# A change to a kernel

A Trainium2 kernel in Tile. Each change is traced through the code before it is run; then its result is given, and at the end why.

## The inputs

From the reference program:

~~~python
D_MODEL = 2048
BATCH = 1
SEQ = 512
DEPTH = 1
DEC_BATCH = 8
DEC_SEQ = 4
PAST_LEN = 2048
PAGE_SIZE = 128
N_META = 16
WINDOW = 128
BLOCK = 128
A_HEADS = 16
A_KV_HEADS = 4
A_GROUP = A_HEADS // A_KV_HEADS
A_HEAD_DIM = 64
A_ROT_DIM = A_HEAD_DIM // 4
A_ROPE_THETA = 500000.0
A_WIDTH = A_HEADS * A_HEAD_DIM
A_KV_WIDTH = A_KV_HEADS * A_HEAD_DIM
R_HEADS = 8
R_KEY_DIM = 128
R_VAL_DIM = 256
R_QK_WIDTH = R_HEADS * R_KEY_DIM
R_V_WIDTH = R_HEADS * R_VAL_DIM
R_ROPE_THETA = 10000.0
R_CHUNK = 128
EPS = 1e-6
GN_EPS = 1e-5
NEG_INF = -1e30
SPLITS = (A_WIDTH, A_KV_WIDTH, A_KV_WIDTH, A_WIDTH, R_QK_WIDTH, R_QK_WIDTH, R_V_WIDTH, R_V_WIDTH, D_MODEL, D_MODEL)
SPLIT_POINTS = tuple(int(s) for s in np.cumsum(SPLITS)[:-1])
IN_WIDTH = sum(SPLITS)
kernel_name = "hybrid_swa_sink_retention_meta_step"
_first_inputs = setup_inputs
_narrow_inputs = setup_inputs
~~~

The reference program's inputs, by name, type and shape:

~~~text
x_prompt: float32 [1, 512, 2048]
x_sample: float32 [8, 4, 2048]
cache_win_k: float32 [1, 8, 128, 4, 64]
cache_win_v: float32 [1, 8, 128, 4, 64]
state_ret: float32 [1, 8, 8, 128, 256]
meta_tokens: float32 [16, 2048]
norm_gain: float32 [1, 2048]
w_in: float32 [1, 2048, 12800]
q_norm_gain: float32 [1, 64]
k_norm_gain: float32 [1, 64]
attn_sinks: float32 [1, 16]
ret_gn_gain: float32 [1, 2048]
ret_gn_bias: float32 [1, 2048]
w_branch_attn: float32 [1, 1024, 2048]
w_branch_ret: float32 [1, 2048, 2048]
w_out: float32 [1, 2048, 2048]
~~~

## The kernel

This version passes the check below. Parts that the changes do not touch are left out, as marked.

~~~python
from contextlib import ExitStack
import numpy as np
import concourse.bass as bass
import concourse.tile as tile
from concourse import mybir
from concourse._compat import with_exitstack
F32 = mybir.dt.float32
F32R = mybir.dt.float32r
AF = mybir.ActivationFunctionType
ALU = mybir.AluOpType
AX = mybir.AxisListType
P = 128
D = 2048
NK = 16
SEQ = 512
NS = 32
NM = 16
TF = 560
TC = 544
NEG = -1e30
RH = 8
LG = np.log(1.0 - np.exp(np.linspace(np.log(1.0 / 32), np.log(1.0 / 512), RH))).astype(np.float32)
C_QA, C_KA, C_VA, C_ZA = 0, 1024, 1280, 1536
C_QR, C_KR, C_VR, C_ZR, C_GA, C_GR = 2560, 3584, 4608, 6656, 8704, 10752
def rope_angles(pos, rot, theta):
    half = rot // 2
    arg = np.float32(-np.log(theta) * 2.0) * np.arange(half, dtype=np.float32) / np.float32(rot)
    inv = np.exp(arg.astype(np.float64))
    ang = pos.astype(np.float32)[:, None] * inv.astype(np.float32)[None, :]
    a = ang.astype(np.float64)
    return np.cos(a).astype(np.float32), np.sin(a).astype(np.float32)
def shape_tables():
# ... lines 33 to 35 left out
    pos = np.concatenate([16 + np.arange(SEQ), 2048 + np.tile(np.arange(4), 8), np.arange(NM)])
# ... lines 37 to 77 left out
        for t1 in range(4):
# ... lines 79 to 90 left out
TABLES = shape_tables()
@with_exitstack
def hybrid_step(ctx: ExitStack, tc: tile.TileContext, A, O):
    nc = tc.nc
    NSLOT = 50
    NLATE = 27
    NRAW = 6
    NSPL = 6
    W_AHEAD = 3
    NACT = 4
    LAG = 2
    D2, D3, D4, DQ = 2, 4, 3, 5
    ctx.enter_context(tc.manual_schedule())
    const = ctx.enter_context(tc.tile_pool(name="const", bufs=1))
    slotp = ctx.enter_context(tc.tile_pool(name="slotp", bufs=NSLOT))
    spl = ctx.enter_context(tc.tile_pool(name="spl", bufs=NSPL))
    k4 = ctx.enter_context(tc.tile_pool(name="k4", bufs=NRAW))
    sm = ctx.enter_context(tc.tile_pool(name="sm", bufs=3))
    dram = ctx.enter_context(tc.tile_pool(name="dram", bufs=1, space=bass.MemoryType.DRAM))
    st_setup, st_att, st_ret = ExitStack(), ExitStack(), ExitStack()
    pmain = ctx.enter_context(tc.tile_pool(name="pmain", bufs=2, space=bass.MemoryType.PSUM))
    psetup = st_setup.enter_context(tc.tile_pool(name="psetup", bufs=4, space=bass.MemoryType.PSUM))
    att = st_att.enter_context(tc.tile_pool(name="att", bufs=1))
    pools = {}
    def slot(dt=F32, name="slot"):
        return slotp.tile([P, TF], dt, tag="slot", name=name)
    def t4(dt=F32, name="t4"):
        return k4.tile([P, 1024], dt, tag="k4", name=name)
    def psb(name="psb"):
        return pools["side"].tile([P, 512], F32, tag="ps", name=name)
    def psmain(name="pm"):
        return pmain.tile([P, 2, 512], F32, tag="pm", name=name)
    def cst(shape, name, src=None, dt=F32):
        t = const.tile(shape, dt, name=name)
        if src is not None:
            nc.sync.dma_start(t, src)
        return t
    def tr(out, in_, n=P):
        nc.tensor.transpose(out, in_, ident[:n, :n])
    def split(hi, lo, src, eng=nc.vector):
        nc.scalar.activation(out=hi, in_=src, func=AF.Copy)
        eng.tensor_tensor(out=lo, in0=src, in1=hi.bitcast(F32), op=ALU.subtract)
    def r3(ap, n):
        return ap.rearrange("p (a n) -> p a n", n=n)
    a_scr = dram.tile([8, P, TC], F32, name="a_scr")
    m_scr = dram.tile([NK, P, TC], F32, name="m_scr")
    g_scr = dram.tile([NK, P, TC], F32, name="g_scr")
    r_scr = dram.tile([NK, P, TC], F32, name="r_scr")
    s_scr = dram.tile([NK, P, TC], F32, name="s_scr")
# ... lines 140 to 144 left out
    xp = A["x_prompt"][0].rearrange("(i p) d -> i p d", p=P)
    def load_x(i, cs=range(4)):
        for c in cs:
            t = slot(name="xin")
            nc.sync.dma_start(t[:, :512], xp[i][:, c * 512:c * 512 + 512])
            xparts[i].append(t[:, :512])
    ident = const.tile([P, P], F32, name="ident")
    gains_r = const.tile([48, P], F32, name="gains_r")
    def load_ext():
        xparts[4] = []
        for c in range(2):
            t = t4(name="xext")
            cs = slice(c * 1024, c * 1024 + 1024)
            nc.sync.dma_start(t[0:NS], A["x_sample"].rearrange("b t d -> (b t) d")[:, cs])
            nc.sync.dma_start(t[NS:48], A["meta_tokens"][:, cs])
            xparts[4] += [t[:48, :512], t[:48, 512:1024]]
    def rsqrt(out, in_, scale, eps, n):
        p = in_.shape[0]
        nc.vector.tensor_scalar(out=out, in0=in_, scalar1=scale, scalar2=eps, op0=ALU.mult, op1=ALU.add)
        nc.gpsimd.tensor_tensor(out=out, in0=out, in1=nhalf[:p, :n], op=ALU.pow)
    gains = cst([P, 48], "gains")
    xrs = cst([P, 5], "xrs")
    def sq(i, c):
        n = P if i < 4 else 48
        junk = att.tile([P, 512], F32, name="xjunk", bufs=2)
        x = xparts[i][c]
        if c % 2 == 0:
            nc.scalar.activation(out=junk[:n, :512], in_=x, func=AF.Square, accum_out=ss[:n, i, c:c + 1])
        else:
            nc.vector.scalar_tensor_tensor(out=junk[:n, :512], in0=x, scalar=1.0, in1=x, op0=ALU.mult,
                                           op1=ALU.mult, accum_out=ss[:n, i, c:c + 1])
    def norm(i):
        n = P if i < 4 else 48
        r = xrs[:, i:i + 1]
        nc.vector.tensor_reduce(out=r, in_=ss[:, i], axis=AX.X, op=ALU.add)
        rsqrt(r, r, 1.0 / D, 1e-6, 1)
        for c in range(4):
            x = xparts[i][c]
            if c == 3:
                nc.scalar.activation(out=x, in_=x, func=AF.Copy, scale=r[:n])
            else:
                nc.vector.tensor_scalar(out=x, in0=x, scalar1=r[:n], scalar2=None, op0=ALU.mult)
    XH, XL = [], []
    def make_x(k, half):
# ... lines 189 to 191 left out
        px = psetup.tile([P, 512], F32, tag="px", name="px")
        c0, c1 = (0, 256) if half == 0 else (256, TF)
# ... lines 194 to 202 left out
    def start(j0, j1):
        load_x(0)
        nc.sync.dma_start(ident, A["c_ident"])
        for i, nm in enumerate(("norm_gain", "ret_gn_gain", "ret_gn_bias")):
            nc.sync.dma_start(gains_r[16 * i:16 * i + 16], A[nm].rearrange("o (k p) -> (o k) p", p=P))
        load_x(1)
        run_load(j0, 0)
        run_load(j0, 1)
        run_load(j1, 0)
        load_x(2)
        load_ext()
        load_x(3)
        run_load(j1, 1)
        for t, src in late_loads:
            nc.sync.dma_start(t, src)
        pg = psetup.tile([P, 512], F32, tag="px", name="pg")
        tr(pg[:, :48], gains_r, 48)
        nc.vector.tensor_copy(gains, pg[:, :48])
        for i in range(2):
            for c in range(4):
                sq(i, c)
            norm(i)
        for j in (j0, j1):
            j.cuts = ((0, 256), (256, TF))
        for k in range(3):
            make_x(k, 0)
        run_split(j0, 0)
        plan = {2: "20 21", 4: "22 23", 6: "n2", 9: "40 41", 10: "42 43", 11: "n4", 14: "30 31", 15: "32 33"}
        for k in range(NK):
            if k + 3 < NK:
                make_x(k + 3, 0)
            if k >= LAG:
                run_mm(j0, k - LAG, (0,))
            for o in plan.get(k, "").split():
                if o[0] == "n":
                    norm(int(o[1]))
                else:
                    sq(int(o[0]), int(o[1]))
            if k in (1, 5, 8):
                run_split(j0, {1: 1, 5: 2, 8: 3}[k])
            if k in (11, 13):
                run_split(j1, {11: 0, 13: 1}[k])
        norm(3)
        for k in range(NK - LAG, NK):
            run_mm(j0, k, (0,))
        for k in range(3):
            make_x(k, 1)
        j1.ahead = 8
        for k in range(j1.ahead):
            run_mm(j1, k, (0,))
        for k in range(NK):
            run_mm(j0, k, (1,))
            if k + 3 < NK:
                make_x(k + 3, 1)
            if k in (8, 13):
                run_split(j1, {8: 2, 13: 3}[k])
        st_setup.close()
        pools["side"] = ctx.enter_context(tc.tile_pool(name="pside", bufs=4, space=bass.MemoryType.PSUM))
        j0.evac(None)
    late_loads = []
    def lcst(shape, name, src, pool=const):
        t = pool.tile(shape, F32, name=name)
        late_loads.append((t, src))
        return t
# ... lines 267 to 269 left out
    qkg = att.tile([P, 2, 1, 64], F32, name="qkg")
# ... lines 271 to 273 left out
    sinkr = att.tile([P, 1], F32, name="sinkr")
    sel = lcst([16, P], "sel", A["c_sel"], pool=att)
    sinkc = lcst([16, 1], "sinkc", A["attn_sinks"].rearrange("o h -> h o"), pool=att)
    class Job:
        def __init__(self, w, c0, nk, rhs, n, evac, pre=None, need=None, kdone=None):
            self.w, self.c0, self.nk, self.rhs, self.n, self.evac = w, c0, nk, rhs, n, evac
            self.pre, self.need, self.kdone, self.cuts, self.ahead = pre, need, kdone, None, 0
            self.ps, self.raw = None, None
            self.nsteps = nk // 4
    class Pair:
        STEPS = ((1, 0, True), (6, 1, True), (5, 2, True), (7, 1, False), (2, 0, False), (4, 1, False), (3, 2, False))
        nsteps = 7
        count = [0]
        def __init__(self, w, c0, nk, rhs, n, evac, pre=None, need=None, func=AF.Copy):
            self.w, self.c0, self.nk, self.rhs, self.n, self.evac = w, c0, nk, rhs, n, evac
            self.pre, self.need, self.func = pre, need, func
            self.raw, self.wsp = {}, {}
            self.y, self.got = None, 0
    pair_banks = []
    borrowed = [3]
    def pair_load(job, q):
        f, k = ((0, 0), (1, 0), (1, 1), (0, 1))[q]
        kh = job.nk // 2
        t = t4(name="wraw")
        wv = job.w[k * kh * P:(k + 1) * kh * P, job.c0 + f * P:job.c0 + f * P + P].rearrange("(k p) c -> p k c", p=P)
        nc.sync.dma_start(r3(t[:, :kh * P], P), wv)
        job.raw[q] = t[:, :kh * P]
        job.got += 1
    def wsum(out, a, b):
        nc.vector.tensor_tensor(out=out, in0=a, in1=b, op=ALU.add)
    def pair_sum(job, s):
        n = job.nk // 2 * P
        r = job.raw
        if s == 0:
            r["x"] = t4(name="wsum")[:, :n]
            wsum(r["x"], r[0], r[1])
        elif s == 1:
            wsum(r[0], r["x"], r[2])
        elif s == 2:
            wsum(r[1], r[1], r[2])
        elif s == 3:
            wsum(r[0], r[0], r[3])
    def pair_split(job, s):
        n = job.nk // 2 * P
        r = job.raw
        if s == 0:
            pair_sum(job, 0)
        src = r[0] if s < 2 else r.pop({2: 1, 3: "x", 4: 3, 5: 2, 6: 0}[s])
        hi, lo = (spl.tile([P, 1024], F32R, tag="spl", name="wspl")[:, :n] for _ in range(2))
        split(hi, lo, src)
        job.wsp[s] = r3(hi, P), r3(lo, P)
        pair_sum(job, s + 1)
    def pair_step(job, s):
        if s == 0:
            if not pair_banks:
                pair_banks.extend(psb(f"pp{i}") for i in range(4))
            c = 3 * Pair.count[0]
            Pair.count[0] += 1
            job.ps = [pair_banks[(c + i) % 4][:, :job.n] for i in range(3)]
            job.y = job.pre()
        n = job.n
        form, bank, fresh = Pair.STEPS[s]
        wh, wl = job.wsp.pop(s)
        kh = job.nk // 2
        seq = [(wh, k, q) for k in range(kh) for q in range(2)] + [(wl, k, 0) for k in range(kh)]
        for i, (w, k, q) in enumerate(seq):
            nc.tensor.matmul(job.ps[bank], w[:, k], job.rhs(form, k)[q], start=fresh and i == 0,
                             stop=i == len(seq) - 1, skip_group_check=True)
            if i % 6 == 5:
                clock[0] += 1
                side_step()
        a, b, d = job.ps
        (y0a, y0b), (y1a, y1b) = ((y[:, :n], y[:, n:2 * n]) for y in job.y)
        if s == 0:
            nc.scalar.activation(out=y1a, in_=a, func=AF.Copy)
        elif s == 1:
            nc.vector.tensor_tensor(out=y0b, in0=b, in1=y1a, op=ALU.add)
        elif s == 3:
            nc.vector.tensor_tensor(out=y1b, in0=b, in1=y1a, op=ALU.add)
            nc.vector.scalar_tensor_tensor(out=y1b, in0=d, scalar=-1.0, in1=y1b, op0=ALU.mult, op1=ALU.subtract)
        elif s == 4:
            nc.scalar.activation(out=y0a, in_=a, func=job.func)
        elif s == 5:
            nc.vector.scalar_tensor_tensor(out=y1a, in0=b, scalar=-1.0, in1=y1a, op0=ALU.mult, op1=ALU.subtract)
        elif s == 6:
            nc.vector.tensor_tensor(out=y0b, in0=d, in1=y0b, op=ALU.add)
        job.evac(s)
    def run_load(job, hf):
        if isinstance(job, Pair):
            return pair_load(job, hf)
        if hf == 0:
            job.raw, job.wsp = job.raw or {}, {}
        raw = t4(name="wraw")
        nk, n = (2, 512) if job in outs else (8, P)
        wv = job.w[hf * nk * P:(hf + 1) * nk * P, job.c0:job.c0 + n].rearrange("(k p) c -> p k c", p=P)
        nc.sync.dma_start(r3(raw, n), wv)
        job.raw[hf] = raw
    def run_split(job, s, eng=nc.vector):
        if isinstance(job, Pair):
            return pair_split(job, s)
        if s == 0 and job.pre:
            job.pre()
        if job in outs:
            src = r3(job.raw[s // 2], 512)[:, s % 2]
            if s % 2:
                hi, lo = (late(F32R, "wspl")[:, :512] for _ in range(2))
            else:
                wt = spl.tile([P, 2, 512], F32R, tag="spl", name="wspl")
                hi, lo = wt[:, 0], wt[:, 1]
        else:
            src = r3(job.raw[s // 2], P)[:, 4 * (s % 2):4 * (s % 2) + 4]
            wt = spl.tile([P, 2, 4, P], F32R, tag="spl", name="wspl")
            hi, lo = wt[:, 0], wt[:, 1]
        split(hi, lo, src, eng)
        job.wsp[s] = hi, lo
        if s % 2 == 1 and job not in outs:
            job.raw.pop(s // 2)
    def run_mm(job, k, hs=(0, 1)):
        if k == 0 and not job.ps:
            job.ps = psmain("pproj")
        ps = job.ps
        cuts = job.cuts or ((0, job.n), (job.n, 2 * job.n))
        wh, wl = (w[:, k % 4] for w in job.wsp[k // 4])
        xh, xl = job.rhs(k)
        st, en = k == 0, k == job.nk - 1
        for w, x, a, e in ((wh, xh, st, False), (wh, xl, False, False), (wl, xh, False, en)):
            for h in hs:
                c0, c1 = cuts[h]
                nc.tensor.matmul(ps[:, h, :c1 - c0], w, x[:, c0:c1], start=a, stop=e)
    outs = []
    waiting, active = [], []
    clock = [0]
    def side_add(gen, delay=2):
        waiting.append([gen, clock[0] + delay])
    def side_step(nact=NACT, force=False):
        while waiting and len(active) < nact:
            active.append(waiting.pop(0))
        best = None
        for e in list(active):
            if e[1] <= clock[0] or force:
                if best is None or e[1] < best[1]:
                    best = e
                if not force:
                    break
        if best is None:
            return bool(active)
        try:
            d = next(best[0])
            best[1] = clock[0] + (d or 2)
        except StopIteration:
            active.remove(best)
        return True
    def side_drain(cond=lambda: False):
        while not cond() and (active or waiting):
            side_step(force=True)
    def run_jobs(jobs):
        steps = [(j, s) for j in jobs + outs for s in range(j.nsteps)]
        loads = [(j, h) for j in jobs + outs for h in range(4 if isinstance(j, Pair) else j.nsteps // 2)]
        start(jobs[0], jobs[1])
        loaded, done_ = 4, 8
        def held(job, s):
            return 2 if isinstance(job, Pair) else (s + 1) % 2 if job in outs else 1
        def lacking(job, s):
            return isinstance(job, Pair) and job.got < (3 if s < 2 else 4)
        def load_more():
            nonlocal loaded
            while loaded < len(loads):
                job = loads[loaded][0]
                live = sum(len(j.raw) for j in seen if j.raw)
                if isinstance(job, Pair) or job in outs:
                    spare = any(isinstance(j, Pair) and j.raw and not j.begun for j in seen + [job])
                    if live + spare >= NRAW - borrowed[0]:
                        return
                elif live >= 3:
                    return
                if job not in seen:
                    job.begun = False
                    job.raw = {}
                    seen.append(job)
                run_load(*loads[loaded])
                loaded += 1
        seen = [jobs[0], jobs[1]]
        for i, (j, s) in enumerate(steps):
            if i < 4:
                continue
            while done_ <= min(i + W_AHEAD, len(steps) - 1):
# ... lines 460 to 467 left out
                run_split(*steps[done_])
                steps[done_][0].begun = True
                done_ += 1
                load_more()
            seen[:] = [q for q in seen if q.raw or not getattr(q, "begun", True)]
            if isinstance(j, Pair):
                if s == 0 and j.need:
                    side_drain(j.need)
                pair_step(j, s)
                continue
            if j in outs:
                out_step(j, s)
                continue
            if s == 0 and j.need:
                side_drain(j.need)
            for k in range(4 * s, 4 * s + 4):
                run_mm(j, k, (1,) if k < j.ahead else (0, 1))
                if j.kdone:
                    j.kdone(k)
                if k == j.nk - 1:
                    j.evac(r3ps(j))
# ... lines 489 to 492 left out
    def r3ps(job):
        return job.ps[:, :, :job.n]
    def xr(k):
        return XH[k], XL[k]
    def evac_copy(ps, dst, n):
        nc.scalar.activation(out=r3(dst[:, :2 * n], n), in_=ps, func=AF.Copy)
    KH, KL = [None] * 4, [None] * 4
    done = {}
    rt = {}
    kxT = att.tile([P, 2, 48], F32, name="kxT")
    V4 = att.tile([P, 1024], F32, name="v4a")
    V4v = r3(V4, 256)
    vx = att.tile([48, 256], F32, name="vx")
    vz = att.tile([P, 4, 2, 64], F32, name="vz")
    nc.gpsimd.memset(vz, 0.0)
    vms = att.tile([P, 4, P], F32R, name="vms")
    qz = att.tile([P, 1024], F32, name="qz")
    qzv = qz.rearrange("p (b g c) -> p b g c", b=8, g=4)
    nc.gpsimd.memset(qz, 0.0)
    szs = att.tile([P, 8, 32], F32, name="szs")
    def to_tokens(raw, next_):
        kt = att.tile([P, 5, P], F32, tag="kt", name="kt", bufs=2)
        pa, pb = psb("pta"), psb("ptb")
        for i in range(4):
            tr(pa[:, i * P:i * P + P], raw[:, i * P:i * P + P])
        w = next_
        tr(pb[:w, :P], raw[:, SEQ:SEQ + w])
        nc.gpsimd.memset(kt[:, 4], 1.0)
        nc.scalar.activation(out=kt[:, 0:4], in_=r3(pa, P), func=AF.Copy)
        nc.vector.tensor_copy(kt[:w, 4], pb[:w, :P])
        return kt
    def norm_rope(kt, which):
        kv = kt.rearrange("p a (h d) -> p (a h) d", d=64)
        k4d = kt.rearrange("p a (h d) -> p a h d", d=64)
        sq = att.tile([P, 10, 64], F32, tag="sq", name="sq", bufs=1)
        nc.scalar.activation(out=sq, in_=kv, func=AF.Square)
        rs = sm.tile([P, 10, 1], F32, name="rs")
# ... lines 530 to 535 left out
        t1 = att.tile([P, 5, 2, 16], F32, name="rt1")
        t2 = att.tile([P, 5, 2, 16], F32, name="rt2")
# ... lines 538 to 543 left out
    def k_side(n, raw):
# ... lines 545 to 557 left out
        for j in range(2):
            kh, kl = (att.tile([P, TF], F32R, tag="kk", name=q, bufs=8) for q in ("kh", "kl"))
# ... lines 560 to 570 left out
        for b in range(8):
            nc.sync.dma_start(O["win_k_sample"][0, b, 124:128, 2 * n:2 * n + 2, :],
                         kt[4 * b:4 * b + 4, 4].rearrange("p (h d) -> p h d", d=64))
    def v_side(n, raw):
        pa, pb = psb("pva"), psb("pvb")
        for i in range(4):
# ... lines 577 to 579 left out
        cs = slice(n * P, n * P + P)
# ... lines 581 to 594 left out
    def pair_side(i, raw, get_sz):
# ... lines 596 to 604 left out
        Q = []
# ... lines 606 to 619 left out
        for blk in range(4):
            side_add(block_side(i, blk, Q, st, get_sz))
    def block_side(i, blk, Q, st, get_sz):
        g = i // 2
        nkeys = 272 if blk else 144
        c0 = 144 * (blk - 1) if blk else 0
# ... lines 626 to 629 left out
        mx = sm.tile([P, 2], F32, name="mx")
        sums = sm.tile([P, 2], F32, name="sums")
# ... lines 632 to 640 left out
        nmx = sm.tile([P, 2], F32, name="nmx")
        es = sm.tile([P, 2], F32, name="es")
# ... lines 643 to 654 left out
        pc = sm.tile([P, 4, 2, NM], F32, tag="s512", name="pc", bufs=9)
# ... lines 656 to 662 left out
        PT = slot(name="PT")
# ... lines 664 to 672 left out
        for src, rh in ((V4v[:, max(blk - 1, 0), gs], 0), (V4v[:, blk, gs], P)):
# ... lines 674 to 682 left out
        ms = st["ms"][:, blk * P:blk * P + P]
# ... lines 684 to 690 left out
        nc.tensor.matmul(po, vms[:, g], st["ms"][:, :512], start=False, stop=True, skip_group_check=True)
# ... lines 692 to 696 left out
    def sample_load(b2):
        t, m = att.tile([P, 1024], F32, name="kvc", bufs=2), slot(name="smk")
        tv = t.rearrange("p (s b d) -> p s b d", s=2, b=2)
        for q, nm in enumerate(("k", "v")):
            nc.sync.dma_start(tv[:, q], A["cache_win_" + nm][0, 2 * b2:2 * b2 + 2].rearrange("b p h d -> p b (h d)"))
        mv = r3(m[:, :352], 176)
        nc.sync.dma_start(mv, A["c_smask"][2 * b2:2 * b2 + 2].rearrange("b p n -> p b n"))
        return tv[:, 0], tv[:, 1], mv
    smp = []
    def sample_work(bb, st):
        for b in range(bb, 8, 2):
# ... lines 708 to 720 left out
            mx = sm.tile([P, 1], F32, name="smx")
            sums = sm.tile([P, 1], F32, name="ssum")
            nmx = sm.tile([P, 1], F32, name="snmx")
            es = sm.tile([P, 1], F32, name="ses")
# ... lines 725 to 737 left out
            PT = slot(name="sPT")
# ... lines 739 to 752 left out
    def sample_side():
# ... lines 754 to 773 left out
        oas = att.tile([P, 8, 8, 4], F32, tag="oas", name="oas", bufs=1)
# ... lines 775 to 790 left out
        pools["ret"] = st_ret.enter_context(tc.tile_pool(name="ret", bufs=1))
        for i in range(2):
            rt["qp", i] = pools["ret"].tile([P, 4, 32], F32, name=f"qpad{i}")
            rt["qd", i] = pools["ret"].tile([P, 2, 4, 32], F32, name=f"qpd{i}")
            nc.gpsimd.memset(rt["qp", i], 0.0)
            nc.gpsimd.memset(rt["qd", i], 0.0)
        for i in range(3):
            rt["rep", i] = pools["ret"].tile([P, P], F32, name=f"rep{i}")
            nc.gpsimd.memset(rt["rep", i], 0.0)
        done["ret"] = True
    def copy_windows():
        for nm in ("k", "v"):
            nc.sync.dma_start(O[f"win_{nm}_sample"][0, :, 0:124], A[f"cache_win_{nm}"][0, :, 4:128])
    w_in = A["w_in"][0]
    def job_raw(c0, n, after):
        def ev(ps):
            t = slot(name="raw")
            if job.cuts:
                for h, (a, b) in enumerate(job.cuts):
                    nc.scalar.activation(out=t[:, a:b], in_=job.ps[:, h, :b - a], func=AF.Copy)
            else:
                evac_copy(ps, t, n)
            side_add(after(t), 3)
        job = Job(w_in, c0, NK, xr, n, ev)
        return job
    szt = {}
    def job_act(c0, func, store):
        def ev(ps):
            t = slot(name="sz")
            nc.scalar.activation(out=r3(t[:, :TC], 272), in_=ps, func=func)
            store(t)
        return Job(w_in, c0, NK, xr, 272, ev)
    jobs = []
# ... lines 824 to 827 left out
    def mark(fn):
        jobs[-1].evac = (lambda e: (lambda ps: (e(ps), fn())))(jobs[-1].evac)
# ... lines 830 to 835 left out
    def load_rope():
        rt["c"], rt["s"] = slot(name="rcos"), slot(name="rsin")
        nc.sync.dma_start(rt["c"][:, :TF], A["c_rcos"])
        nc.sync.dma_start(rt["s"][:, :TF], A["c_rsin"])
    mark(load_rope)
    def job_rope(c0, n, store):
        def ev(ps):
            o, t = slot(name="rot"), slot(name="rtmp")
            c, s = r3(rt["c"][:, :2 * n], n), r3(rt["s"][:, :2 * n], n)
            ov, tv = r3(o[:, :2 * n], n), r3(t[:, :2 * n], n)
            nc.vector.tensor_tensor(out=ov, in0=ps, in1=c, op=ALU.mult)
            nc.vector.tensor_tensor(out=tv[0:64], in0=ps[64:128], in1=s[64:128], op=ALU.mult)
            nc.vector.tensor_tensor(out=tv[64:128], in0=ps[0:64], in1=s[0:64], op=ALU.mult)
            nc.gpsimd.tensor_tensor(out=o[:, :2 * n], in0=o[:, :2 * n], in1=t[:, :2 * n], op=ALU.add)
            store(o)
        return Job(w_in, c0, NK, xr, n, ev)
    def ret_side(h, R):
# ... lines 853 to 857 left out
        def r512(dt=F32, name="r512"):
            return rp_.tile([P, P], dt, tag="r512", name=name, bufs=7)
        def r1k(dt=F32, name="r1k"):
            return rp_.tile([P, 256], dt, tag="r1k", name=name, bufs=15)
        def r2k(dt=F32, name="r2k"):
            return rp_.tile([P, 512], dt, tag="r2k", name=name, bufs=7)
# ... lines 864 to 874 left out
        for t, src in zip(reps, (kT, R["v"][0], R["v"][1])):
# ... lines 876 to 915 left out
        kwm = rp_.tile([P, 1024], F32R, name="kwm")
# ... lines 917 to 919 left out
        Vh, Vl = t4(F32R, "rvh"), rp_.tile([P, 1024], F32R, name="rvl", bufs=1)
# ... lines 921 to 946 left out
        def split_state(c):
            Sh[c], Sl[c] = r1k(F32R, "Sh"), r1k(F32R, "Sl")
            split(Sh[c], Sl[c], S[c])
# ... lines 950 to 990 left out
        on = rp_.tile([P, 1024], F32, name="on")
        onv = r3(on, 256)
        ons = r1k(name="ons")
        def gnorm(srcs, dsts):
            k = len(srcs)
            st = sm.tile([P, 2, 6], F32, name="gst")
            mv = sm.tile([P, 2, 2], F32, name="gmv")
            rs = sm.tile([P, 2], F32, name="grs")
# ... lines 999 to 1032 left out
        if h == RH - 1:
            yield 1
            st_ret.close()
            pools["late"] = ctx.enter_context(tc.tile_pool(name="late", bufs=NLATE))
            done["late"] = True
            borrowed[0] = 0
    for h in range(RH):
        R = {"v": {}}
        jobs.append(job_rope(C_KR + h * P, 280, lambda t, R=R: R.__setitem__("k", t)))
        jobs.append(job_rope(C_QR + h * P, 272, lambda t, R=R: R.__setitem__("q", t)))
        for n in range(2):
            def ev(ps, R=R, n=n, h=h):
                t = slot(name="rvraw")
                evac_copy(ps, t, 280)
                R["v"][n] = t
                if n == 1:
                    side_add(ret_side(h, R))
            jobs.append(Job(w_in, C_VR + (2 * h + n) * P, NK, xr, 280, ev))
    RHI, RLO, AH, AL = [], [], [], []
    def late(dt=F32, name="late"):
        return pools["late"].tile([P, TC], dt, tag="late", name=name)
# ... lines 1054 to 1070 left out
    XF = []
    NPLAIN = 8
    free_late = [NLATE]
    def xtile(name):
        if free_late[0]:
            free_late[0] -= 1
            return late(F32R, name)
        return slot(F32R, name)
    def sum_forms(b11, b12, b21, b22, u, t):
        h = 272
        nc.vector.tensor_tensor(out=u[:, :h], in0=b11, in1=b12, op=ALU.subtract)
        nc.vector.scalar_tensor_tensor(out=u[:, h:TC], in0=u[:, :h], scalar=-1.0, in1=b22, op0=ALU.mult,
                                       op1=ALU.subtract)
        nc.vector.tensor_tensor(out=t[:, :h], in0=b22, in1=b12, op=ALU.subtract)
        nc.vector.scalar_tensor_tensor(out=t[:, h:TC], in0=u[:, h:TC], scalar=-1.0, in1=b21, op0=ALU.mult,
                                       op1=ALU.subtract)
# ... lines 1087 to 1110 left out
    def flush():
        while pending:
            pending.pop(0)()
    def gate_pair(c0, func, scr, n, gate=None):
        t = {}
        def pre():
            t["y"] = [slot(name="gy") for _ in range(2)]
            return t["y"]
        def store(i):
            y = t["y"][i][:, :TC]
            if gate:
                nc.vector.tensor_tensor(out=y, in0=y, in1=t["r"][i][:, :TC], op=ALU.mult)
            nc.sync.dma_start(scr[n + i], y)
        def last():
            y = t["y"][0][:, 272:TC]
            nc.scalar.activation(out=y, in_=y, func=func)
            store(0)
        def steps(s):
            if s == 0:
                flush()
            if s == 2 and gate:
                t["r"] = [slot(name="rv") for _ in range(2)]
                for i in range(2):
                    nc.sync.dma_start(t["r"][i][:, :TC], scr[n + i])
            if s == 6:
                y = t["y"][1][:, :TC]
                nc.scalar.activation(out=y, in_=y, func=func)
                store(1)
                if job is gates[-1]:
                    last()
                else:
                    pending.append(last)
            if s == 0 and job is gates[-1]:
                side_add(load_split(a_scr, 8, AH, AL, lambda: True, late))
        job = Pair(w_in, c0 + n * P, NK, lambda p, k: XF[k][p], 272, steps, pre=pre,
                   need=lambda: len(XF) == 8, func=func)
        return job
    def gate_store(n):
        def f(t):
            r = slot(name="rv")
            nc.sync.dma_start(r[:, :TC], r_scr[n])
            nc.vector.tensor_tensor(out=t[:, :TC], in0=t[:, :TC], in1=r[:, :TC], op=ALU.mult)
            nc.sync.dma_start(r_scr[n], t[:, :TC])
        return f
# ... lines 1155 to 1163 left out
    def ftile(dt, name):
        if free_slots[0]:
            free_slots[0] -= 1
            return slot(dt, name)
        return late(dt, name)
    RF = []
    def load_forms(scr, nkh, forms):
        h = 272
        borrowed[0] = 2
        for k in range(nkh):
            t1, t2 = slot(name="ld"), slot(name="ld")
            nc.sync.dma_start(t1[:, :TC], scr[k])
            nc.sync.dma_start(t2[:, :TC], scr[k + nkh])
            yield 3
            u, t = t4(name="fu"), t4(name="ft")
            sum_forms(t1[:, :h], t1[:, h:TC], t2[:, :h], t2[:, h:TC], u, t)
            yield 3
            f = {}
            one = ftile(F32R, "f1")
            split(one[:, :h], one[:, h:TC], t1[:, :h])
            f[1] = one[:, :h], one[:, h:TC]
            for src, (p, q) in ((t2, (2, 3)), (u, (5, 6)), (t, (7, 4))):
                hi, lo = ftile(F32R, "fh"), ftile(F32R, "fl")
                split(hi[:, :TC], lo[:, :TC], src[:, :TC])
                f[p] = hi[:, :h], lo[:, :h]
                f[q] = hi[:, h:TC], lo[:, h:TC]
                yield 3
            forms.append(f)
        borrowed[0] = 0
    def job_ya(n):
        t = {}
        def pre():
            t[0] = slot(name="sga")
            nc.sync.dma_start(t[0][:, :TC], s_scr[n])
        def ev(ps):
            tv = r3(t[0][:, :TC], 272)
            nc.vector.tensor_tensor(out=tv, in0=ps, in1=tv, op=ALU.mult)
            nc.sync.dma_start(m_scr[n], t[0][:, :TC])
        return Job(A["w_branch_attn"][0], n * P, 8, lambda k: (AH[k], AL[k]), 272, ev, pre=pre,
                   need=lambda: len(AH) == 8)
    for n in range(NK):
        jobs.append(job_ya(n))
        if n == 0:
            mark(lambda: side_add(load_forms(r_scr, 8, RF)))
    M32 = {}
    MH, ML, MS = [], [], []
    def mtile(name):
        return slot(F32R, name)
    def split_m(k):
        h, l = mtile("mh"), mtile("ml")
        split(h[:, :512], l[:, :512], M32[k][:, :512])
        if not MS:
            MS.append(slot(name="ms"))
        nc.gpsimd.tensor_copy(MS[0][:, 32 * k:32 * k + 32], M32[k][:, 512:TC])
        MH.append(h)
        ML.append(l)
    def job_yr(q):
        t = {}
        end = q == NK // 2 - 1
        def pre():
            t["y"] = [late(name="y") for _ in range(2)]
            return t["y"]
        def fetch():
            t["s"], t["m"] = [slot(name="sgl") for _ in range(2)], [late(name="m1l") for _ in range(2)]
            for i in range(2):
                nc.sync.dma_start(t["s"][i][:, :TC], g_scr[2 * q + i])
                nc.sync.dma_start(t["m"][i][:, :TC], m_scr[2 * q + i])
        def finish(i):
            y, m = t["y"][i][:, :TC], t["m"][i][:, :TC]
            nc.vector.tensor_tensor(out=y, in0=y, in1=t["s"][i][:, :TC], op=ALU.mult)
            nc.vector.tensor_tensor(out=m, in0=m, in1=y, op=ALU.add)
            if q in AWAY:
                nc.sync.dma_start(m_scr[2 * q + i], m)
            else:
                M32[2 * q + i] = t["m"][i]
        def steps(s):
            if q and s in (1, 3):
                rest[q - 1](s // 2)
            if s == 2:
                fetch()
            if not end:
                return
            if s == 3:
                for k in (2 * p + i for p in AWAY for i in range(2)):
                    M32[k] = slot(name="m1l")
                    nc.sync.dma_start(M32[k][:, :TC], m_scr[k])
            for k in {3: range(2), 4: range(2, 5), 5: range(5, 8), 6: range(8, 14)}.get(s, ()):
                split_m(k)
            if s == 6:
                finish(0)
                finish(1)
                split_m(14)
                split_m(15)
        rest.append(finish)
        return Pair(A["w_branch_ret"][0], 2 * q * P, NK, lambda p, k: RF[k][p], 272, steps, pre=pre,
                    need=lambda: len(RF) == 8)
    AWAY = (4, 5)
    rest = []
    for q in range(NK // 2):
        jobs.append(job_yr(q))
    banks = []
    xsm = A["x_sample"].rearrange("b t d -> (b t) d")
    ysm = O["y_sample"].rearrange("b t d -> (b t) d")
    def out_mm(j, blk, k):
        wh, wl = j.wsp[k]
        h, l = (m[k][:, blk * P:blk * P + P] for m in (MH, ML))
        for i, (x, w) in enumerate(((h, wh), (h, wl), (l, wh))):
            nc.tensor.matmul(j.banks[blk], x, w, start=k == 0 and i == 0, stop=k == NK - 1 and i == 2)
    def out_sample(j, k0):
        for g in range(4):
            k = k0 + g
            nc.tensor.matmul(j.banks[4][32 * g:32 * g + 32], MS[0][:, 32 * k:32 * k + 32],
                             r3(j.raw[k // 2], 512)[:, k % 2], start=k0 == 0, stop=k0 == NK - 4, skip_group_check=True)
            if g % 2:
                j.raw.pop(k // 2)
    def out_load(j):
        cs = slice(j.c0, j.c0 + 512)
        for blk in range(4):
            t = late(name="xres")
            nc.sync.dma_start(t[:, :512], A["x_prompt"][0, blk * P:blk * P + P, cs])
            j.x.append(t[:, :512])
        t = late(name="xs")
        nc.sync.dma_start(t[:NS, :512], xsm[:, cs])
        j.x.append(t[:NS, :512])
    def out_evac(j, blk):
        cs = slice(j.c0, j.c0 + 512)
        o, x = j.banks[blk], j.x[blk]
        if blk < 4:
            n = 2 if j is outs[-1] and blk == 3 else 1
            for i in range(n):
                c = slice(i * 512 // n, (i + 1) * 512 // n)
                nc.vector.tensor_tensor(out=x[:, c], in0=o[:, c], in1=x[:, c], op=ALU.add)
                nc.sync.dma_start(O["y_prompt"][0, blk * P:blk * P + P, cs][:, c], x[:, c])
        else:
            for i in range(4):
                nc.vector.tensor_tensor(out=x, in0=o[32 * i:32 * i + 32], in1=x, op=ALU.add)
            nc.sync.dma_start(ysm[:, cs], x)
    def out_step(j, s):
        if not banks:
            side_drain()
            banks.extend(psb(f"pout{i}") for i in range(4))
            for i in range(2):
                t = psmain(name=f"pout{4 + i}")
                banks.extend(t[:, q] for q in range(2))
        if s == 0:
            j.x, j.banks = [], [banks[i] for i in ((0, 1, 2, 3, 4), (6, 7, 0, 1, 5), (2, 3, 6, 7, 4),
                                                   (0, 1, 2, 3, 5))[outs.index(j)]]
        if s == 6:
            out_load(j)
        last = j is outs[-1]
        if not last or s < NK - 4:
            for blk in range(4):
                out_mm(j, blk, s)
        if s % 4 == 3:
            out_sample(j, s - 3)
        if s == NK - 1:
            for blk in (4, 0, 1, 2, 3) if last else range(5):
                if last and blk < 4:
                    for k in range(NK - 4, NK):
                        out_mm(j, blk, k)
                out_evac(j, blk)
    for c in range(4):
        j = Job(A["w_out"][0], c * 512, NK, None, 0, None)
        j.nsteps = NK
        outs.append(j)
    run_jobs(jobs)
    side_drain()
_INS = ["x_prompt", "x_sample", "cache_win_k", "cache_win_v", "state_ret", "meta_tokens", "norm_gain", "w_in",
        "q_norm_gain", "k_norm_gain", "attn_sinks", "ret_gn_gain", "ret_gn_bias", "w_branch_attn",
        "w_branch_ret", "w_out"]
_OUTS = [("y_prompt", (1, 512, 2048)), ("y_sample", (8, 4, 2048)), ("win_k_prompt", (1, 1, 128, 4, 64)),
         ("win_v_prompt", (1, 1, 128, 4, 64)), ("ret_prompt", (1, 1, 8, 128, 256)),
         ("win_k_sample", (1, 8, 128, 4, 64)), ("win_v_sample", (1, 8, 128, 4, 64)),
         ("ret_sample", (1, 8, 8, 128, 256))]
def kernel(**inputs):
# ... lines 1339 to 1341 left out
    arrays, ins, outs = {}, {}, {}
# ... lines 1343 to 1345 left out
    for name, a in arrays.items():
        ins[name] = nc.dram_tensor(name, a.shape, mybir.dt.from_np(a.dtype), kind="ExternalInput").ap()
    for name, shape in _OUTS:
        outs[name] = nc.dram_tensor("o_" + name, shape, F32, kind="ExternalOutput").ap()
# ... lines 1350 to 1354 left out
~~~

## The check

Each version is built for the chip and then run in the instruction-level simulator with its race detector on. The run must end, and the outputs must be finite and agree with the reference within bounds. A version can fail by a data race, a semaphore race, a deadlock, NaN or inf, wrong values, a read of memory that it has not written, or a refusal by the build. The simulator fills memory that was never written with NaN and refuses most reads of bytes that still belong to an earlier tile. Tile gives a tile its slot at its first write; tiles of one tag take their slots in the order in which the code first writes them, while other ready work may be reordered; a deadlock over slots is found when the kernel is built. The race detector takes semaphore waits and drains, with what follows from them, as order. Queue order serves between TensorE's matmuls and transposes, except in the row-tile case below; on another engine it does not order a compute instruction's write after an earlier compute instruction's read, whatever the distance. It also counts as data races, when nothing orders them, two engines on one PSUM bank and 32-partition quadrant, reads included; two matmuls from different row tiles of one tiling mode into one bank and quadrant; and two Pool instructions in which different Q7 cores both read or both write the same 16 partitions, the cores being counted from each operand's start partition. A wait on an engine's compute instruction covers its earlier compute instructions. Most reads of SBUF or PSUM bytes last written under another tensor's name are refused, padding included.

## Change 1, to the kernel above

~~~diff
--- before.py
+++ after.py
@@ -278,12 +278,13 @@
         def __init__(self, w, c0, nk, rhs, n, evac, pre=None, need=None, kdone=None):
             self.w, self.c0, self.nk, self.rhs, self.n, self.evac = w, c0, nk, rhs, n, evac
             self.pre, self.need, self.kdone, self.cuts, self.ahead = pre, need, kdone, None, 0
+            self.banked, self.tile = False, None
             self.ps, self.raw = None, None
             self.nsteps = nk // 4
     class Pair:
         STEPS = ((1, 0, True), (6, 1, True), (5, 2, True), (7, 1, False), (2, 0, False), (4, 1, False), (3, 2, False))
         nsteps = 7
-        count = [0]
+        bank = 0
         def __init__(self, w, c0, nk, rhs, n, evac, pre=None, need=None, func=AF.Copy):
             self.w, self.c0, self.nk, self.rhs, self.n, self.evac = w, c0, nk, rhs, n, evac
             self.pre, self.need, self.func = pre, need, func
@@ -327,8 +328,8 @@
         if s == 0:
             if not pair_banks:
                 pair_banks.extend(psb(f"pp{i}") for i in range(4))
-            c = 3 * Pair.count[0]
-            Pair.count[0] += 1
+            c = Pair.bank
+            Pair.bank += 3
             job.ps = [pair_banks[(c + i) % 4][:, :job.n] for i in range(3)]
             job.y = job.pre()
         n = job.n
@@ -364,33 +365,29 @@
         if hf == 0:
             job.raw, job.wsp = job.raw or {}, {}
         raw = t4(name="wraw")
-        nk, n = (2, 512) if job in outs else (8, P)
-        wv = job.w[hf * nk * P:(hf + 1) * nk * P, job.c0:job.c0 + n].rearrange("(k p) c -> p k c", p=P)
-        nc.sync.dma_start(r3(raw, n), wv)
+        wv = job.w[hf * 8 * P:(hf + 1) * 8 * P, job.c0:job.c0 + P].rearrange("(k p) c -> p k c", p=P)
+        nc.sync.dma_start(r3(raw, P), wv)
         job.raw[hf] = raw
     def run_split(job, s, eng=nc.vector):
         if isinstance(job, Pair):
             return pair_split(job, s)
         if s == 0 and job.pre:
             job.pre()
-        if job in outs:
-            src = r3(job.raw[s // 2], 512)[:, s % 2]
-            if s % 2:
-                hi, lo = (late(F32R, "wspl")[:, :512] for _ in range(2))
-            else:
-                wt = spl.tile([P, 2, 512], F32R, tag="spl", name="wspl")
-                hi, lo = wt[:, 0], wt[:, 1]
-        else:
-            src = r3(job.raw[s // 2], P)[:, 4 * (s % 2):4 * (s % 2) + 4]
-            wt = spl.tile([P, 2, 4, P], F32R, tag="spl", name="wspl")
-            hi, lo = wt[:, 0], wt[:, 1]
+        src = r3(job.raw[s // 2], P)[:, 4 * (s % 2):4 * (s % 2) + 4]
+        wt = spl.tile([P, 2, 4, P], F32R, tag="spl", name="wspl")
+        hi, lo = wt[:, 0], wt[:, 1]
         split(hi, lo, src, eng)
         job.wsp[s] = hi, lo
-        if s % 2 == 1 and job not in outs:
+        if s % 2 == 1:
             job.raw.pop(s // 2)
     def run_mm(job, k, hs=(0, 1)):
         if k == 0 and not job.ps:
-            job.ps = psmain("pproj")
+            if job.banked:
+                job.ps = [pair_banks[(Pair.bank + h) % 4] for h in range(2)]
+                Pair.bank += 2
+            else:
+                t = job.tile = psmain("pproj")
+                job.ps = [t[:, h] for h in range(2)]
         ps = job.ps
         cuts = job.cuts or ((0, job.n), (job.n, 2 * job.n))
         wh, wl = (w[:, k % 4] for w in job.wsp[k // 4])
@@ -399,8 +396,7 @@
         for w, x, a, e in ((wh, xh, st, False), (wh, xl, False, False), (wl, xh, False, en)):
             for h in hs:
                 c0, c1 = cuts[h]
-                nc.tensor.matmul(ps[:, h, :c1 - c0], w, x[:, c0:c1], start=a, stop=e)
-    outs = []
+                nc.tensor.matmul(ps[h][:, :c1 - c0], w, x[:, c0:c1], start=a, stop=e)
     waiting, active = [], []
     clock = [0]
     def side_add(gen, delay=2):
@@ -427,12 +423,12 @@
         while not cond() and (active or waiting):
             side_step(force=True)
     def run_jobs(jobs):
-        steps = [(j, s) for j in jobs + outs for s in range(j.nsteps)]
-        loads = [(j, h) for j in jobs + outs for h in range(4 if isinstance(j, Pair) else j.nsteps // 2)]
+        steps = [(j, s) for j in jobs for s in range(j.nsteps)]
+        loads = [(j, h) for j in jobs for h in range(4 if isinstance(j, Pair) else j.nsteps // 2)]
         start(jobs[0], jobs[1])
         loaded, done_ = 4, 8
         def held(job, s):
-            return 2 if isinstance(job, Pair) else (s + 1) % 2 if job in outs else 1
+            return 2 if isinstance(job, Pair) else 1
         def lacking(job, s):
             return isinstance(job, Pair) and job.got < (3 if s < 2 else 4)
         def load_more():
@@ -440,7 +436,7 @@
             while loaded < len(loads):
                 job = loads[loaded][0]
                 live = sum(len(j.raw) for j in seen if j.raw)
-                if isinstance(job, Pair) or job in outs:
+                if isinstance(job, Pair):
                     spare = any(isinstance(j, Pair) and j.raw and not j.begun for j in seen + [job])
                     if live + spare >= NRAW - borrowed[0]:
                         return
@@ -475,9 +471,6 @@
                     side_drain(j.need)
                 pair_step(j, s)
                 continue
-            if j in outs:
-                out_step(j, s)
-                continue
             if s == 0 and j.need:
                 side_drain(j.need)
             for k in range(4 * s, 4 * s + 4):
@@ -485,13 +478,11 @@
                 if j.kdone:
                     j.kdone(k)
                 if k == j.nk - 1:
-                    j.evac(r3ps(j))
+                    j.evac(j.ps if j.banked else j.tile[:, :, :j.n])
                 clock[0] += 1
                 side_step()
                 if k % 2:
                     side_step()
-    def r3ps(job):
-        return job.ps[:, :, :job.n]
     def xr(k):
         return XH[k], XL[k]
     def evac_copy(ps, dst, n):
@@ -807,7 +798,7 @@
             t = slot(name="raw")
             if job.cuts:
                 for h, (a, b) in enumerate(job.cuts):
-                    nc.scalar.activation(out=t[:, a:b], in_=job.ps[:, h, :b - a], func=AF.Copy)
+                    nc.scalar.activation(out=t[:, a:b], in_=job.ps[h][:, :b - a], func=AF.Copy)
             else:
                 evac_copy(ps, t, n)
             side_add(after(t), 3)
@@ -1206,15 +1197,12 @@
         if n == 0:
             mark(lambda: side_add(load_forms(r_scr, 8, RF)))
     M32 = {}
-    MH, ML, MS = [], [], []
+    MH, ML = [], []
     def mtile(name):
         return slot(F32R, name)
     def split_m(k):
         h, l = mtile("mh"), mtile("ml")
-        split(h[:, :512], l[:, :512], M32[k][:, :512])
-        if not MS:
-            MS.append(slot(name="ms"))
-        nc.gpsimd.tensor_copy(MS[0][:, 32 * k:32 * k + 32], M32[k][:, 512:TC])
+        split(h[:, :TC], l[:, :TC], M32[k][:, :TC])
         MH.append(h)
         ML.append(l)
     def job_yr(q):
@@ -1261,71 +1249,96 @@
     rest = []
     for q in range(NK // 2):
         jobs.append(job_yr(q))
-    banks = []
+    OF = []
+    NPO = 4
+    free_out = [16]
     xsm = A["x_sample"].rearrange("b t d -> (b t) d")
     ysm = O["y_sample"].rearrange("b t d -> (b t) d")
-    def out_mm(j, blk, k):
-        wh, wl = j.wsp[k]
-        h, l = (m[k][:, blk * P:blk * P + P] for m in (MH, ML))
-        for i, (x, w) in enumerate(((h, wh), (h, wl), (l, wh))):
-            nc.tensor.matmul(j.banks[blk], x, w, start=k == 0 and i == 0, stop=k == NK - 1 and i == 2)
-    def out_sample(j, k0):
-        for g in range(4):
-            k = k0 + g
-            nc.tensor.matmul(j.banks[4][32 * g:32 * g + 32], MS[0][:, 32 * k:32 * k + 32],
-                             r3(j.raw[k // 2], 512)[:, k % 2], start=k0 == 0, stop=k0 == NK - 4, skip_group_check=True)
-            if g % 2:
-                j.raw.pop(k // 2)
-    def out_load(j):
-        cs = slice(j.c0, j.c0 + 512)
-        for blk in range(4):
-            t = late(name="xres")
-            nc.sync.dma_start(t[:, :512], A["x_prompt"][0, blk * P:blk * P + P, cs])
-            j.x.append(t[:, :512])
-        t = late(name="xs")
-        nc.sync.dma_start(t[:NS, :512], xsm[:, cs])
-        j.x.append(t[:NS, :512])
-    def out_evac(j, blk):
-        cs = slice(j.c0, j.c0 + 512)
-        o, x = j.banks[blk], j.x[blk]
-        if blk < 4:
-            n = 2 if j is outs[-1] and blk == 3 else 1
-            for i in range(n):
-                c = slice(i * 512 // n, (i + 1) * 512 // n)
-                nc.vector.tensor_tensor(out=x[:, c], in0=o[:, c], in1=x[:, c], op=ALU.add)
-                nc.sync.dma_start(O["y_prompt"][0, blk * P:blk * P + P, cs][:, c], x[:, c])
-        else:
-            for i in range(4):
-                nc.vector.tensor_tensor(out=x, in0=o[32 * i:32 * i + 32], in1=x, op=ALU.add)
-            nc.sync.dma_start(ysm[:, cs], x)
-    def out_step(j, s):
-        if not banks:
-            side_drain()
-            banks.extend(psb(f"pout{i}") for i in range(4))
-            for i in range(2):
-                t = psmain(name=f"pout{4 + i}")
-                banks.extend(t[:, q] for q in range(2))
-        if s == 0:
-            j.x, j.banks = [], [banks[i] for i in ((0, 1, 2, 3, 4), (6, 7, 0, 1, 5), (2, 3, 6, 7, 4),
-                                                   (0, 1, 2, 3, 5))[outs.index(j)]]
+    def otile(name):
+        if free_out[0]:
+            free_out[0] -= 1
+            return slot(F32R, name)
+        return late(F32R, name)
+    def out_forms():
+        h = 272
+        borrowed[0] = 2
+        while len(MH) < NK:
+            yield 1
+        for k in range(8):
+            u, t = t4(name="ou"), t4(name="ot")
+            t1, t2 = M32[k], M32[k + 8]
+            sum_forms(t1[:, :h], t1[:, h:TC], t2[:, :h], t2[:, h:TC], u, t)
+            yield 2
+            f = {1: (MH[k][:, :h], ML[k][:, :h])}
+            for p, c in ((2, 0), (3, h)):
+                f[p] = MH[k + 8][:, c:c + h], ML[k + 8][:, c:c + h]
+            for src, (p, q) in ((u, (5, 6)), (t, (7, 4))):
+                hi, lo = otile("ofh"), otile("ofl")
+                split(hi[:, :TC], lo[:, :TC], src[:, :TC])
+                f[p] = hi[:, :h], lo[:, :h]
+                f[q] = hi[:, h:TC], lo[:, h:TC]
+                yield 2
+            OF.append(f)
+        borrowed[0] = 0
+    def out_load(n):
+        cs = slice(n * P, n * P + 256)
+        x = [late(name="xres") for _ in range(2)]
+        for i in range(2):
+            nc.sync.dma_start(r3(x[i][:, :512], 256),
+                              A["x_prompt"][0, 256 * i:256 * i + 256, cs].rearrange("(b p) c -> p b c", p=P))
+        xs = slot(name="xs")
+        nc.sync.dma_start(xs[:NS, :256], xsm[:, cs])
+        return x + [xs]
+    def out_side(n, y, x):
+        cs = slice(n * P, n * P + 256)
+        pt, ps = psmain("pout"), psmain("pouts")
+        for i in range(2):
+            for b in range(2):
+                for j in range(2):
+                    c = 256 * b + P * j
+                    tr(pt[:, i, c:c + P], y[j][:, 256 * i + P * b:256 * i + P * b + P])
+            nc.vector.tensor_tensor(out=x[i][:, :512], in0=pt[:, i], in1=x[i][:, :512], op=ALU.add)
+            nc.sync.dma_start(O["y_prompt"][0, 256 * i:256 * i + 256, cs].rearrange("(b p) c -> p b c", p=P),
+                              r3(x[i][:, :512], 256))
+            yield 2
+        for j in range(2):
+            tr(ps[:NS, 0, P * j:P * j + P], y[j][:, SEQ:TC])
+        nc.vector.tensor_tensor(out=x[2][:NS, :256], in0=ps[:NS, 0, :256], in1=x[2][:NS, :256], op=ALU.add)
+        nc.sync.dma_start(ysm[:, cs], x[2][:NS, :256])
+    oy, ox = {}, {}
+    def job_out(n):
+        def ev(ps):
+            y = oy[n] = late(name="oy")
+            for h in range(2):
+                nc.scalar.activation(out=y[:, 272 * h:272 * h + 272], in_=ps[h][:, :272], func=AF.Copy)
+            if n % 2:
+                side_add(out_side(n - 1, [oy.pop(n - 1), oy.pop(n)], ox.pop(n - 1)))
+            else:
+                ox[n] = out_load(n)
+        job = Job(A["w_out"][0], n * P, NK, lambda k: (MH[k], ML[k]), 272, ev, need=lambda: len(MH) == NK)
+        job.banked = True
+        return job
+    def out_pair(n):
+        t = {}
+        def pre():
+            t["y"] = [late(name="oy") for _ in range(2)]
+            return t["y"]
+        def steps(s):
+            if s == 2:
+                t["x"] = out_load(n)
+            if s == 6:
+                side_add(out_side(n, t["y"], t["x"]), 1)
+        return Pair(A["w_out"][0], n * P, NK, lambda p, k: OF[k][p], 272, steps, pre=pre, need=lambda: len(OF) == 8)
+    mark_last = jobs[-1].evac
+    def with_forms(s):
+        mark_last(s)
         if s == 6:
-            out_load(j)
-        last = j is outs[-1]
-        if not last or s < NK - 4:
-            for blk in range(4):
-                out_mm(j, blk, s)
-        if s % 4 == 3:
-            out_sample(j, s - 3)
-        if s == NK - 1:
-            for blk in (4, 0, 1, 2, 3) if last else range(5):
-                if last and blk < 4:
-                    for k in range(NK - 4, NK):
-                        out_mm(j, blk, k)
-                out_evac(j, blk)
-    for c in range(4):
-        j = Job(A["w_out"][0], c * 512, NK, None, 0, None)
-        j.nsteps = NK
-        outs.append(j)
+            side_add(out_forms())
+    jobs[-1].evac = with_forms
+    for n in range(NPO):
+        jobs.append(job_out(n))
+    for n in range(NPO, NK, 2):
+        jobs.append(out_pair(n))
     run_jobs(jobs)
     side_drain()
 _INS = ["x_prompt", "x_sample", "cache_win_k", "cache_win_v", "state_ret", "meta_tokens", "norm_gain", "w_in",
~~~

### Trace

1. The hunks, in order.
 - `Job` gains `banked` and `tile`; `Pair.count` becomes the running index `Pair.bank`.
 - `pair_step` takes banks from `Pair.bank` and adds 3.
 - `run_load`/`run_split` lose their `outs` branches (tags `k4`, `spl`, `late`).
 - `run_mm` makes `job.ps` a list of two banks, either from `pair_banks` or from one `pm` tile.
 - `run_jobs` loses `outs`; its evac argument becomes `j.ps` or `j.tile[:, :, :j.n]`.
 - `job_raw` indexes `job.ps[h]`.
 - `split_m` splits 544 columns; `MS` goes.
 - The output stage becomes four banked Jobs and six Pairs, with `out_forms`, `otile`, `out_load`, `out_side` (tags `slot`, `late`, `k4`, `pm`).

2. Does bank numbering stay right? Before: `c = 3 * count`. Now `Pair.bank` runs 0, 3, 6, which gives the same remainders. Banked Jobs take `(Pair.bank + h) % 4` and add 2. `pair_banks` is filled by the first gate Pair, long before any output Job. A Job's two halves lie in two different banks, each with one `start=a` at k=0. The Trainium skill's PSUM page says a `first_mm` clears the bits of a whole bank on the quadrants written, so one group per bank is safe. The next user of a bank comes after the evacuation that reads it, on the same tile, so a generated wait orders them.

3. Do the first Jobs still evacuate? `j0` with cuts (0,256),(256,560) writes `ps[0][:, :256]` and `ps[1][:, :304]`; `job.ps[h][:, :b - a]` reads exactly those. `j0.evac(None)` needs no argument. Unbanked jobs get `job.tile[:, :, :j.n]`, the old view. Banked ones read `ps[h][:, :272]`, as written. Closed.

4. Are `MH`/`ML` complete over 544 columns? `M32[k]` is written over `[:, :TC]`, by `finish` or by the reload from `m_scr`. `split_m` writes `[:, :TC]` of a 560-wide slot, and readers use 0:272 and 272:544. All 16 are split by step 6 of the last `job_yr`; `with_forms` calls `mark_last(s)` first. So `need` holds and the `while len(MH) < NK` loop never spins.

5. Do the output forms match the Pair algebra? `load_forms` uses t1 = block k, t2 = block k+8, form 1 = t1 first half, 2/3 = t2 halves, 5/6 = u halves, 7/4 = t halves. `out_forms` uses `M32[k]`, `M32[k + 8]`, and the same assignments. `sum_forms` writes `u[:, :544]` and `t[:, :544]`, and `split` reads that range. Same for weights: `pair_load` takes rows by `kh = 8` and columns `c0 + f*128`. Values agree.

6. Slots: `M32` now lives past `split_m`. Does `slot` (50) overflow? `MH`/`ML` keep 32. `M32[8..11]` sit in slots, 4 of them. `otile` takes 16 slots over k=0..3. Before iteration k's splits, `sum_forms` has done the last read of `M32[k+8]`. After k=0: 32+3+4 = 39; after k=3: 32+0+16 = 48. `xs` adds one per output pair of tiles; two make 50. During the last `job_yr` itself, the longer life adds little: at step 6 the count ends at 32+4 = 36, the two `sgl` having been read by then, with RF matmuls all issued, and `MS` is gone.

7. Could three `xs` be live? `out_load(0)` runs after Job 0, its `out_side` starts two ticks after Job 1 and yields 2 twice, done before Job 2 ends 16 ticks later. For Pairs, `out_side` starts 1 tick after step 6; the next `out_load` is at step 2, 12 ticks on. So at most two, and normally one.

8. `late` (27): 12 `M32` tiles (0..7, 12..15). `otile` draws late tiles for k=4..7. After k=3, eight remain; each later k frees two and adds four, ending at 16. Output tiles: two `oy`/`y` and two `xres`, possibly doubled, make 8. 16+8 = 24. Before that, with 12 `M32`, the outputs add 4. Fits.

9. `k4` (6): `out_forms` holds u and t. Jobs load only while `live < 3`, and the first Pair load sees 3 < 4, giving 4 raws; 4+2 = 6. An unbegun Pair then counts as spare, leaving room for `"x"`. Could the Pair starve under `borrowed[0] = 2`, its s=2 needing `got` 4? The generator starts at tick 2 after the last yr step, and has 24 yields of 2, ending at about tick 50. The split of Pair step 0 comes at Job 3's s=1, after tick 52, when `borrowed[0]` is 0 again. The waiting lines in `run_jobs` are left out, but this count does not need them.

10. PSUM for `out_side`: `pt` and `ps` are two `pm` tiles of two; no Job uses `pm` after `job_ya`. One `out_side` ends before the next begins, so both tiles are free by then. Vector reads `pt[:, i]` after its four transposes, while TensorE writes the other bank for i=1. A wait is generated for each.

11. Layout: `tr` takes y[j] columns 256i+128b, 128 tokens, to `pt[:, i, 256b+128j]`. `xres` holds `(b p) c -> p b c` with c = 256, so token 256i+128b+p, column 128j+feature. Agrees with the store. Samples: a [128,32] input gives [32,128] in `ps[:NS, 0, 128j]`; `xs[:NS, :256]` was loaded whole. Each Vector add has one PSUM input and an SBUF output.

12. Is y finished when transposed? Step 3 writes y1b, 4 y0a, 5 y1a, 6 y0b; `steps(6)` follows them all. The default `func` is Copy. For Jobs, `ev` writes both 272 halves of `oy`. The last side generators are emptied by the final `side_drain()`.

13. Left-out lines of `run_jobs` could name `outs`; that is not judged. The printed uses of `outs`, `r3ps` and `MS` are all gone.

14. Weighing: nothing found fails. The riskiest new access is `out_forms` reading `M32` after its old last use and taking 16 slots; `sum_forms` before the `otile` calls in each iteration keeps the count at 48 plus `xs`. The forecast is a pass, with the tight slot count the remaining doubt.

Verdict before the run: it passes the check (chance of passing: 77 in 100).

### Result

The version passed the check.

## Why change 1 passed

A near version deadlocked:

~~~text
DeadlockException: Deadlock detected!
Tile ofl_19604 (needed by I-19606, InstTensorTensor from kernel.py::132) is waiting for a slot of tag 'late' of pool 'late' (bufs=27); all of that tag's slots are held by m1l_17957, m1l_18186, m1l_18187, m1l_18880, m1l_19106, m1l_19107, ofh_19349, ofh_19368, ofh_19407, ofh_19423, ofh_19469, ofh_19490, ofh_19527, ofh_19543, ofh_19584, ofh_19603, ofl_19350, ofl_19369, ofl_19408, ofl_19424, ofl_19470, ofl_19491, ofl_19528, ofl_19544, ofl_19585, oy_19460, xs_19467.
If the tiles on a line above must be live at the same time, raise bufs= for their tag or give some of them another tag.
  line 1363, in kernel: with tile.TileContext(nc) as tc:
~~~

From that version to this one:

~~~diff
--- before.py
+++ after.py
@@ -1252,5 +1252,5 @@
     OF = []
     NPO = 4
-    free_out = [20]
+    free_out = [16]
     xsm = A["x_sample"].rearrange("b t d -> (b t) d")
     ysm = O["y_sample"].rearrange("b t d -> (b t) d")
@@ -1258,6 +1258,6 @@
         if free_out[0]:
             free_out[0] -= 1
-            return late(F32R, name)
-        return slot(F32R, name)
+            return slot(F32R, name)
+        return late(F32R, name)
     def out_forms():
         h = 272
@@ -1283,9 +1283,9 @@
     def out_load(n):
         cs = slice(n * P, n * P + 256)
-        x = [slot(name="xres") for _ in range(2)]
+        x = [late(name="xres") for _ in range(2)]
         for i in range(2):
             nc.sync.dma_start(r3(x[i][:, :512], 256),
                               A["x_prompt"][0, 256 * i:256 * i + 256, cs].rearrange("(b p) c -> p b c", p=P))
-        xs = late(name="xs")
+        xs = slot(name="xs")
         nc.sync.dma_start(xs[:NS, :256], xsm[:, cs])
         return x + [xs]
~~~

The riskiest spot is the pool `late` (`bufs=27`) while `out_forms` builds the forms. Twelve `M32` tiles (0..7 and 12..15) lie in `late`; only 8..11 are in `slot`.

In the near version `free_out = [20]` sent the first 20 form tiles to `late`. At k=4, `sum_forms` has used `M32[0..4]` and 8..12, leaving six `m1l` tiles. The message lists those six, ten `ofh`, nine `ofl`, one `oy`, one `xs`: 27. The tile refused is the twentieth form tile, an `ofl`; 28 are needed. The next `m1l` tiles free only at k=5, later in the same generator. `oy` and `xs` free only in the `out_side` that Job 1's evacuation adds, which also runs later.

This version sends the first 16 to `slot` (`free_out = [16]`, `return slot(F32R, name)`). At k=4, `late` holds 6 + 4 form tiles, plus one `oy` and two `xres`: 13. By k=7 no `m1l` remains and 16 form tiles do; with at most eight output tiles, 24. In `slot`, 32 + 16 = 48 after k=3, plus `xs`, at most 50.

The rule, that live tiles of a tag cannot exceed `bufs`, comes from the message.

On a chip. No chip run of this version is shown, and a pass in the simulator leaves that open.

The trace in hindsight. Steps 6 and 8 decided it. The recount agrees: 12 `M32` tiles in `late`, eight left after k=3, 16 form tiles by k=7, and 48 in `slot` after k=3. Step 9's "24 yields of 2" also holds: three yields for each of eight k, so the forms finish near tick 50, before tick 52. Step 8's "with 12 `M32`, the outputs add 4" is an over-count that stays within 27. Step 6 checks only step 6 of the last `job_yr`, not its steps 3 to 5; the run settles that. The waiting lines of `run_jobs` that step 9 set aside, and step 13's left-out lines, are settled for the simulator by the pass.

To carry over. When a change keeps source tiles alive while new tiles are built from them, count each tag step by step, subtracting sources at their last read. Which pool takes the first tiles, and how many of them, while most sources still live, can decide whether it fits.
